# A change to a kernel

A Trainium2 kernel in raw Bass. Each change is traced through the code before it is run; then its result is given, and at the end why.

## The inputs

From the reference program:

~~~python
D_MODEL = 1024
BATCH = 1
SEQ = 256
DEPTH = 2
CHUNK = 64
D_MIX = D_MODEL
D_LRU = D_MIX // 2
LRU_BLOCKS = 8
LRU_BLOCK = D_LRU // LRU_BLOCKS
CONV_WIDTH = 4
LRU_C = 8.0
D_ATTN = D_MIX - D_LRU
HEAD_DIM = 64
N_Q_HEADS = D_ATTN // HEAD_DIM
N_KV_HEADS = 2
Q_PER_KV = N_Q_HEADS // N_KV_HEADS
D_KV = N_KV_HEADS * HEAD_DIM
WINDOW = 128
WINDOW_CHUNKS = WINDOW // CHUNK
BAND = WINDOW_CHUNKS * CHUNK
ROT_DIM = HEAD_DIM // 4
ROPE_THETA = 500000.0
MASK_VALUE = -1e30
OFF_GATE = D_LRU
OFF_Q = 2 * D_LRU
OFF_K = OFF_Q + D_ATTN
OFF_V = OFF_K + D_KV
D_IN = OFF_V + D_KV
D_FF = 2816
N_EXPERTS = 8
TOP_K = 2
D_FF_EXPERT = 2816
MOE_BLOCK = 256
N_DENSE = (DEPTH + 1) // 2
N_MOE = DEPTH // 2
DEEPNORM_ALPHA = (2 * DEPTH) ** 0.25
DEEPNORM_BETA = (8 * DEPTH) ** -0.25
LN_EPS = 1e-5
kernel_name = 'hybrid_rglru_swa_moe_deepnorm'
F32 = jnp.float32
~~~

The reference program's inputs, by name, type and shape:

~~~text
x: float32 [1, 256, 1024]
ln1_g: float32 [2, 1024]
ln1_b: float32 [2, 1024]
w_in: float32 [2, 1024, 1792]
conv_w: float32 [2, 4, 512]
conv_b: float32 [2, 512]
lru_wa: float32 [2, 8, 64, 64]
lru_ba: float32 [2, 512]
lru_wx: float32 [2, 8, 64, 64]
lru_bx: float32 [2, 512]
lru_lambda: float32 [2, 512]
attn_sink: float32 [2, 8]
w_out: float32 [2, 1024, 1024]
ln2_g: float32 [2, 1024]
ln2_b: float32 [2, 1024]
ffn_w_gate: float32 [1, 1024, 2816]
ffn_w_up: float32 [1, 1024, 2816]
ffn_w_down: float32 [1, 2816, 1024]
router_w: float32 [1, 1024, 8]
router_b: float32 [1, 8]
exp_w_gate: float32 [1, 8, 1024, 2816]
exp_w_up: float32 [1, 8, 1024, 2816]
exp_w_down: float32 [1, 8, 2816, 1024]
~~~

## The kernel

This version passes the check below. Parts that the changes do not touch are left out, as marked.

~~~python
from contextlib import ExitStack
import numpy as np
import concourse.bass as bass
from concourse import mybir
F32 = mybir.dt.float32
F32R = mybir.dt.float32r
I32 = mybir.dt.int32
U32 = mybir.dt.uint32
ALU = mybir.AluOpType
ACT = mybir.ActivationFunctionType
AX = mybir.AxisListType.X
P = 128
T = 256
NT = T // P
# ... lines 15 to 22 left out
NKV = 2
CH = 64
# ... lines 25 to 94 left out
class Steps:
    def __init__(self, eng, sem):
        self.eng, self.sem, self.base, self.k = eng, sem, 0, 0
    def link(self, ins):
        self.mark(ins)
        self.settle()
    def mark(self, ins):
        self.k += 1
        ins.then_inc(self.sem, 1)
    def settle(self):
        self.eng.wait_ge(self.sem, self.base + self.k)
def build(nc, W, x_d, par_d, wbd_d, gb_d, cst_d, rt_d, out_d):
    with ExitStack() as ctx:
        def sb(name, shape, dt=F32):
            return ctx.enter_context(nc.sbuf_tensor(name, shape, dt))
        def sem(name):
            return ctx.enter_context(nc.semaphore(name))
# ... lines 112 to 138 left out
        with nc.sbuf_tensor("scr", [P, 10384], F32) as scr:
# ... lines 140 to 142 left out
        S = sb("S", [P, NT, P])
# ... lines 144 to 171 left out
        qkv = region(6160, 1536, pat="p (t n) -> p t n", t=NT)
        kd = region(7696, 512, pat="p (t g n) -> p t g n", t=NT, g=NKV)
        pr = region(6160, 2048, pat="p (b r k) -> p b r k", b=4, r=4)
        gb = region(6160, 2048, pat="p (a n) -> p a n", a=2)
        qT = region(8208, 1024, pat="p (r t) -> p r t", r=4)
        ropa = region(8208, 320, pat="p (t h n) -> p t h n", t=NT, h=10)
        ropb = region(8528, 320, pat="p (t h n) -> p t h n", t=NT, h=10)
        kT = region(9232, 640, pat="p (g t) -> p g t", g=NKV)
        vo = region(9872, 256, pat="p (t n) -> p t n", t=NT)
        ve = region(10128, 256, pat="p (t n) -> p t n", t=NT)
# ... lines 182 to 218 left out
                tuple(a[:, 0:NT * FC].rearrange("p (t n) -> p t n", t=NT) for a in (yh, yl)))
        dump = raw[RING - 1][:, D:2 * D]
        y32 = raw[RING - 1][:, 0:512]
        bank = ctx.enter_context(nc.psum_tensor("bank", [P, 8, 512], F32))
        def piece_slot(s):
            if s < RAW:
                return raw[s][:, :]
            return spare[:, :] if s == RAW else xT[:, :, :].rearrange("p k t -> p (k t)")
        def low_slot(s):
            if s < RAW:
                return low[s][:, :]
            return low_spare[:, :] if s == RAW else low_xT[:, :]
        def low_of(p):
            return low_slot(place(p)[0])
        raw_in = [sem(f"raw_in{s}") for s in range(SLOTS)]
        first_half = sem("first_half")
        hi_rdy = sem("hi_rdy")
        lo_rdy = sem("lo_rdy")
        pool_lo = sem("pool_lo")
        used = sem("piece_used")
        x_in = [sem(f"x_in{t}") for t in range(NT)]
        ident_in = sem("ident_in")
        cs_in = sem("cs_in")
        par_in = sem("par_in")
        wbd_in = sem("wbd_in")
        gb_in = sem("gb_in")
        rt_in = sem("rt_in")
        warm_rdy = sem("warm_rdy")
        x_rdy = sem("x_rdy")
        xT_ps = sem("xT_ps")
        xTh_rdy = sem("xTh_rdy")
        xTl_rdy = sem("xTl_rdy")
        u_sb = sem("u_sb")
        uc_rdy = sem("uc_rdy")
        qkv_sb = sem("qkv_sb")
        gate_ps = sem("gate_ps")
        sig_rdy = sem("sig_rdy")
        gelu_rdy = sem("gelu_rdy")
        nsp_e = sem("nsp_e")
        nsp_rdy = sem("nsp_rdy")
        rope_rdy = sem("rope_rdy")
        qT_ps = sem("qT_ps")
        qT_sb = sem("qT_sb")
        at_rdy = sem("at_rdy")
        v_rdy = sem("v_rdy")
        sq_rdy = sem("sq_rdy")
        ylru_rdy = sem("ylru_rdy")
        yh_rdy = sem("yh_rdy")
        yl_rdy = sem("yl_rdy")
        s_ps = sem("s_ps")
        s_max = sem("s_max")
        s_exp = sem("s_exp")
        es_rdy = sem("es_rdy")
        y0_ps = sem("y0_ps")
        seed_rdy = sem("seed_rdy")
        res_rdy = sem("res_rdy")
        hT0_ps = sem("hT_ps_last_chunk_tile0")
        hTh0_rdy = sem("hTh_rdy_last_chunk_tile0")
# ... lines 277 to 282 stand in the diff
        p_rdy = sem("p_rdy")
        pt_ps = sem("pt_ps")
        pt_sb = sem("pt_sb")
        pt2_sb = sem("pt2_sb")
        o_ps = sem("o_ps")
        seeded = sem("seeded")
        seeded1 = sem("seeded1")
        rs_rdy = sem("rs_rdy")
        xc_rdy = sem("xc_rdy")
        xs_rdy = sem("xs_rdy")
        xb_rdy = sem("xb_rdy")
        var_rdy = sem("var_rdy")
        std_rdy = sem("std_rdy")
        gu0_ps = sem("gu0_ps")
        silu_rdy = sem("silu_rdy")
        h_rdy = sem("h_rdy")
        hT_ps = sem("hT_ps")
        hTh_rdy = sem("hTh_rdy")
        hTl_rdy = sem("hTl_rdy")
        lg_ps = sem("lg_ps")
        tw_in = sem("tw_in")
        tw_e = sem("tw_e")
        mk_rdy = sem("mk_rdy")
        pos_ps = sem("pos_ps")
        tab_rdy = sem("tab_rdy")
        order_rdy = sem("order_rdy")
        cnt_rdy = sem("cnt_rdy")
        cnt_ps = sem("cnt_ps")
        pool_step = sem("pool_step")
        freed = sem("narrow_piece_freed")
        xr_sb = sem("xr_sb")
        xg_sb = sem("xg_sb")
        hT_sb = sem("hT_sb")
        y_tail = sem("y_tail")
        ws_sb = sem("ws_sb")
        var_last = sem("var_last")
        wn_rdy = sem("wn_rdy")
        S_rdy = sem("S_rdy")
        xg_ps = sem("xg_ps")
        xgh_rdy = sem("xgh_rdy")
        xgl_rdy = sem("xgl_rdy")
        st_ps = sem("st_ps")
        st_sb = sem("st_sb")
        yl_sb = sem("yl_sb")
        sc_ps = sem("sc_ps")
        acc_rdy = sem("acc_rdy")
        dve_step = sem("dve_step")
        dve_tail = sem("dve_tail")
        out_done = sem("out_done")
        block = ctx.enter_context(nc.Block())
        SB = (0, 1, 7, 6)
        LB = (4, 5, 3, 2)
        def xbank(t, g):
            return 6 * t + g
        @block.sync
        def _(sp):
            sp.dma_start(x[:, 0, :], x_d[0]).then_inc(x_in[0], 16)
            sp.dma_start(raw[0][:, 0:HW], W[0][:, 0:HW]).then_inc(first_half, 16)
# ... lines 341 to 393 left out
        def _(pool):
# ... lines 395 to 403 left out
            def job_tables():
# ... lines 405 to 417 left out
                def total(dst, src, via):
                    link(G.tensor_tensor(via[:, :, 0:4], src[:, :, 0:4], src[:, :, 4:8], ALU.add))
# ... lines 420 to 479 left out
            for l in range(DEPTH):
# ... lines 481 to 486 left out
                pool.wait_ge(pt_ps, 4 * (l + 1))
# ... lines 488 to 504 left out
        def _(pe):
# ... lines 506 to 522 left out
            def keep_warm(n, b, src=ah[:, 4 * T:4 * T + 512]):
                for _ in range(n):
                    nc.tensor.matmul(bank[:, b, :], src[:, 0:P], src, start=True, stop=True)
# ... lines 526 to 531 left out
            def mixer(l):
# ... lines 533 to 559 left out
                        if k % 4 == 0:
                            piece(p, k // 4)
                        last = three(bank[:, b, t * 256:(t + 1) * 256], xTh[:, k, t * P:(t + 1) * P],
                                     xTl[:, k, t * P:(t + 1) * P], wh[:, k, :], wl[:, k, :], k == 0, k == KT - 1)
                        if t == NT - 1 and k % 4 == 3:
                            last.then_inc(used, 1)
                def gates(cp):
                    pe.wait_ge(wbd_in, 16 * (l + 1))
                    pe.wait_ge(uc_rdy, CT * l + 2 * cp + 2)
                    for g in range(2):
                        b = cp if g == 0 else 7 - cp
                        for c in range(2):
                            last = nc.tensor.matmul(bank[:, b, c * T:(c + 1) * T], wbd[:, g, 2 * cp + c, :],
                                                    uc[:, 2 * cp + c, :], start=True, stop=True)
                        last.then_inc(gate_ps, 1)
                if l == 0:
                    pe.wait_ge(warm_rdy, 1)
                    keep_warm(WARM["start"], 6, quiet)
                else:
                    keep_warm(WARM["dense"], 6)
                transpose_x(2 * l, 0)
                if l == 0:
                    keep_warm(WARM["x1"], 5, quiet)
                    queries(0, 0, range(2))
                    transpose_x(0, 1)
                    queries(0, 0, range(2, 4))
                    queries(0, 1)
                    queries(1, 0)
                    queries(1, 1)
                else:
                    queries(0, 0)
                    queries(1, 0, range(2))
                    transpose_x(2 * l, 1, (0,))
                    queries(1, 0, range(2, 3))
                    transpose_x(2 * l, 1, (1,))
                    queries(1, 0, range(3, 4))
                    queries(0, 1)
                    queries(1, 1)
                channels(p0 + 2, 0)
                channels(p0 + 3, 1)
                def heads(j):
                    return lambda t, k: (xTh[:, 2 * j + k, t * P:(t + 1) * P], xTl[:, 2 * j + k, t * P:(t + 1) * P])
                gates(0)
                for t in range(NT):
                    rows(p0 + 4, 4, t)
                gates(1)
                channels(p0 + 5, 5)
                pe.wait_ge(rope_rdy, l + 1)
                for b in range(2):
                    for r in range(2):
                        for t in range(NT):
                            last = nc.tensor.transpose(bank[:, 3 + b, r * T + t * P:r * T + (t + 1) * P],
                                                       qkv[:, t, (2 * b + r) * P:(2 * b + r + 1) * P], ident[:])
                    last.then_inc(qT_ps, 1)
                for g in range(NKV):
                    for t in range(NT):
                        last = nc.tensor.transpose(bank[:, 2, g * T + t * P:g * T + (t + 1) * P],
                                                   kd[:, t, g, :], ident[:])
# ... lines 618 to 630 stand in the diff
                                             qT[d, r, q * CH:(q + 1) * CH], kT[d, g, (q + 1) * CH:(q + 2) * CH],
                                             start=True, stop=True)
                        for s in range(2):
                            d = slice(s * HD, (s + 1) * HD)
                            last = nc.tensor.matmul(bank[64:128, SB[2 * t + s], r * P:(r + 1) * P],
                                                    qT[d, r, (q + 1) * CH:(q + 2) * CH],
                                                    kT[d, g, (q + 1) * CH:(q + 3) * CH], start=True, stop=True)
                            if r == 3 and t == 0:
                                last.then_inc(s_ps, 1)
                        if t:
                            for s in range(2):
                                d = slice(s * HD, (s + 1) * HD)
                                last = nc.tensor.matmul(bank[0:64, SB[2 * t + s], r * P + 64:(r + 1) * P],
                                                        qT[d, r, q * CH:(q + 1) * CH], kT[d, g, q * CH:(q + 1) * CH],
                                                        start=True, stop=True)
                                if r == 3:
                                    last.then_inc(s_ps, 1)
                pe.wait_ge(gelu_rdy, 2 * l + 1)
                pe.wait_ge(yl_rdy, 4 * l + 1)
                for t in range(NT):
                    down(p0 + 7, heads(0), True, False, t)
                def second(k, t, ns=(0, 1)):
                    piece(p0 + 8, k)
                    last = downmm((p0 + 8) % SPLIT, low_of(p0 + 8), k, heads(1)(t, k), False, False, t, ns)
                    if t == NT - 1 and 1 in ns:
                        last.then_inc(used, 1)
                def turn_p(b):
                    pe.wait_ge(p_rdy, 4 * l + b + 1)
                    for r in range(4):
                        last = nc.tensor.transpose(bank[:, SB[b], r * P:(r + 1) * P], pr[:, b, r, :], ident[:])
                    last.then_inc(pt_ps, 1)
                pe.wait_ge(yl_rdy, 4 * l + 2)
                second(0, 0)
                second(0, 1)
                second(1, 0)
                turn_p(0)
                turn_p(1)
# ... lines 668 to 673 stand in the diff
                            pe.wait_ge(pt2_sb if t else pt_sb, 2 * l + 2)
                        for half, v in ((0, ve), (1, vo)):
                            for s in range(2):
                                dst = bank[s * HD:(s + 1) * HD, g, :].rearrange("p (r t) -> p r t", r=2)
                                c0 = t * P + half * CH
                                last = nc.tensor.matmul(dst[:, :, c0:c0 + CH], v[:, t, g * HD:(g + 1) * HD],
                                                        pt[:, 2 * t + s, 2 * g:2 * g + 2, half * CH:(half + 1) * CH],
                                                        start=True, stop=True)
                    last.then_inc(o_ps, 1)
                second(1, 1, (1,))
                for t in range(NT):
                    pe.wait_ge(res_rdy, 4 * l + 2 * t + 2)
                    for j in range(2, 4):
                        pe.wait_ge(yl_rdy, 4 * l + j + 1)
                        down(p0 + 7 + j, heads(j), False, j == 3, t)
            def down(p, act_t, first, last_piece, t):
                for k in range(2):
                    piece(p, k)
                    last = downmm(p % SPLIT, low_of(p), k, act_t(t, k), first and k == 0, last_piece and k == 1, t)
                    if t == NT - 1:
                        last.then_inc(used, 1)
                if last_piece and t == 0:
                    last.then_inc(y0_ps, 1)
            def downmm(slot, wlow, k, parts, st, en, t, ns=(0, 1)):
                sh, sl = parts
                wh = whi[:, slot, k * HW:(k + 1) * HW]
                wl = wlow[:, k * HW:(k + 1) * HW]
                for n in ns:
                    nc.tensor.matmul(bank[:, 2 + 2 * t + n, :], sh, wh[:, n * 512:(n + 1) * 512], start=st, stop=False,
                                     skip_group_check=True)
                for n in ns:
                    nc.tensor.matmul(bank[:, 2 + 2 * t + n, :], sh, wl[:, n * 512:(n + 1) * 512], start=False,
                                     stop=False, skip_group_check=True)
                for n in ns:
                    last = nc.tensor.matmul(bank[:, 2 + 2 * t + n, :], sl, wh[:, n * 512:(n + 1) * 512], start=False,
                                            stop=en, skip_group_check=True)
                return last
            def gate_up(slot, wlow, half, k, th, tl, t, b):
                wh = whi[:, slot, k * 512:(k + 1) * 512]
                wl = wlow[:, k * 512:(k + 1) * 512]
                kk = 4 * half + k
                return three(bank[:, b, :], th[:, kk, t * P:(t + 1) * P], tl[:, kk, t * P:(t + 1) * P],
                             wh, wl, kk == 0, kk == KT - 1)
            def transpose_h(src, nt):
                for t in range(nt):
                    for k in range(2):
                        last = nc.tensor.transpose(bank[:, 6 + t, k * P:(k + 1) * P], src(t, k), ident[:])
                last.then_inc(hT_ps, 1)
            def dense():
                def gate_up_tile(i, half, t):
                    for k in range(4):
                        if k % 2 == 0:
                            piece(MIXP + i, k // 2)
                        last = gate_up((MIXP + i) % SPLIT, low_of(MIXP + i), half, k, xTh, xTl, t, t)
                        if i == 1 and t == 0:
                            if k == 1:
                                transpose_x(1, 1)
                            if k == 3:
# ... lines 732 to 1001 left out
        def _(act):
            act.dma_start(ident[:], cst_d[:, 0:P]).then_inc(ident_in, 16)
            def hi_half(p, h):
# ... lines 1005 to 1010 left out
                nc.scalar.activation(whi[:, p % SPLIT, h * HW:(h + 1) * HW], piece_slot(place(p)[0])[:, h * HW:(h + 1) * HW],
                                     ACT.Copy).then_inc(hi_rdy, 1)
            def hi(p):
                for h in range(2):
                    hi_half(p, h)
            def split_x(ph, t, groups=(0, 1)):
                for g in groups:
                    act.wait_ge(xT_ps, 4 * ph + 2 * t + g + 1)
                    nc.scalar.activation(xTh[:, 4 * g:4 * g + 4, t * P:(t + 1) * P],
                                         bank[:, xbank(t, g), :].rearrange("p (k t) -> p k t", k=4),
                                         ACT.Copy).then_inc(xTh_rdy, 1)
            def std(ph, then_hi):
                for t in range(NT):
# ... lines 1024 to 1031 left out
                    if ph == 2:
                        for g in range(2 - t):
                            act.wait_ge(xT_ps, 12 + 2 * t + g + 1)
                            nc.scalar.activation(xT[:, 4 * g:4 * g + 4, t * P:(t + 1) * P],
                                                 bank[:, xbank(t, g), :].rearrange("p (k t) -> p k t", k=4),
                                                 ACT.Copy).then_inc(xTa_rdy, 1)
            def mixer(l):
                p0 = l * (MIXP + FFP)
                if l == 0:
                    split_x(0, 0, (0,))
                    hi_half(0, 0)
                    split_x(0, 0, (1,))
                    hi_half(0, 1)
                    split_x(0, 1)
                    hi(1)
                    act.wait_ge(nsp_rdy, 1)
                    nc.scalar.activation(nsp[:, 2], nsp[:, 1], ACT.Exp, scale=-1.0).then_inc(nsp_e, 1)
                hi(p0 + 2)
                def rows_out(j, b, o):
                    act.wait_ge(used, 2 * (p0 + j + 1))
                    nc.scalar.activation(qkv[:, :, o * 256:(o + 1) * 256],
                                         bank[:, b, :].rearrange("p (t n) -> p t n", t=NT),
                                         ACT.Copy).then_inc(qkv_sb, 1)
                    hi(p0 + j + 3)
                def sigmoids(cp):
                    for g in range(2):
                        b = cp if g == 0 else 7 - cp
                        act.wait_ge(gate_ps, 4 * l + 2 * cp + g + 1)
                        for c in range(2):
                            o = TAPS * CT + (1 + g) * CT + 2 * cp + c
                            last = nc.scalar.activation(ri[:, g, 2 * cp + c, :], bank[:, b, c * T:(c + 1) * T],
                                                        ACT.Sigmoid, bias=par[:, l, o:o + 1])
                        last.then_inc(sig_rdy, 1)
                hi(p0 + 3)
                act.wait_ge(used, 2 * (p0 + 2))
                for t in range(NT):
                    nc.scalar.activation(qkv[:, t, 0:512], bank[:, 2 + t, :], ACT.Copy).then_inc(qkv_sb, 1)
                hi(p0 + 4)
                for j in range(2):
                    act.wait_ge(used, 2 * (p0 + j + 3))
                    nc.scalar.activation(up[:, 2 * j:2 * j + 2, TAPS:TAPS + T],
                                         bank[:, j, :].rearrange("p (c t) -> p c t", c=2), ACT.Copy).then_inc(u_sb, 1)
                    hi(p0 + 5 + j)
                sigmoids(0)
                rows_out(4, 4, 2)
                sigmoids(1)
                act.wait_ge(nsp_rdy, 2)
                act.wait_ge(sig_rdy, 4 * (l + 1))
                for g in range(2):
                    for c in (2 * g, 2 * g + 1):
                        nc.scalar.activation(avec[:, c, :], ri[:, 0, c, :], ACT.Exp, scale=nsp[:, 0, l, c:c + 1])
                    for c in (2 * g, 2 * g + 1):
                        last = nc.scalar.activation(tmp[:, c, :], ri[:, 0, c, :], ACT.Tanh,
                                                    scale=nsp[:, 1, l, c:c + 1])
                    last.then_inc(at_rdy, 1)
                nc.scalar.activation(junk[:, 7 + l:8 + l], ident[:, 0:1], ACT.Sqrt)
                def gelu(j):
                    act.wait_ge(used, 2 * (p0 + 6 + j))
                    nc.scalar.activation(gel[:, 2 * j:2 * j + 2, :],
                                         bank[:, 5 + j, :].rearrange("p (c t) -> p c t", c=2),
                                         ACT.Gelu_apprx_tanh).then_inc(gelu_rdy, 1)
                for g in range(2):
# ... lines 1094 to 1106 stand in the diff
                nc.scalar.activation(xTh[:, 2:4, :], tmp[:, 2:4, :], ACT.Copy).then_inc(yh_rdy, 1)
                hi(p0 + 8)
                for b in range(4):
                    act.wait_ge(s_max, 5 * l + b + 1)
                    for r in range(4):
                        n = 4 * b + r
                        last = nc.scalar.activation(pr[:, b, r, :], bank[:, SB[b], r * P:(r + 1) * P], ACT.Exp,
                                                    bias=sm[:, 1, n:n + 1], scale=0.125, accum_out=sm[:, 2, n:n + 1])
                    last.then_inc(s_exp, 1)
# ... lines 1116 to 1126 stand in the diff
                                         bank[:, g, :].rearrange("p (r t) -> p r t", r=2), ACT.Copy).then_inc(yh_rdy, 1)
                    hi_half(p0 + 10, g)
                hi(p0 + 11)
                nc.scalar.activation(junk[:, 2 * l:2 * l + 1], ident[:, 0:1], ACT.Sqrt)
                hi_half(p0 + 12, 0)
                std(2 * l, p0 + 12)
            def dense():
                def high_h(c):
                    act.wait_ge(hT_ps, c + 1)
                    nc.scalar.activation(hbuf[c % 2][0], bank[:, 6:8, 0:FC], ACT.Copy).then_inc(hTh_rdy, 1)
                def high_last(t):
                    if t == 0:
                        act.wait_ge(hT0_ps, 1)
                    else:
                        act.wait_ge(hT_ps, NCH)
                    nc.scalar.activation(hbuf[(NCH - 1) % 2][0][:, t, :], bank[:, 6 + t, 0:FC],
                                         ACT.Copy).then_inc(hTh_rdy if t else hTh0_rdy, 1)
                nc.scalar.activation(junk[:, 4:5], ident[:, 0:1], ACT.Silu)
                for i in range(FFP):
                    if i == 0:
                        act.wait_ge(gu0_ps, 1)
                        nc.scalar.activation(hs[:, 0, :], bank[:, 0, 0:FC], ACT.Silu).then_inc(silu_rdy, 1)
                    if i in H_AT:
                        c = H_AT[i]
                        if c:
                            act.wait_ge(hT_ps, c)
                        for t in range(0 if c else 1, NT):
                            if c == NCH - 1 and t == 0:
                                act.wait_ge(gu0_ps, 2)
                            else:
                                act.wait_ge(used, 2 * (MIXP + STEP[("B", c)] + 1))
                            nc.scalar.activation(hs[:, t, :], bank[:, t, 0:FC], ACT.Silu).then_inc(silu_rdy, 1)
                    if i in HT_AT:
                        high_h(HT_AT[i])
                    if i < NT:
                        act.wait_ge(x_rdy, 2 * (i + 1))
                        for n in range(2):
                            nc.scalar.activation(bank[:, 2 + 2 * i + n, :], x[:, i, n * 512:(n + 1) * 512], ACT.Copy,
                                                 scale=ALPHA).then_inc(seed_rdy, 1)
                    if i == T_MID:
                        high_last(0)
                    hi_half(MIXP + i + 2, 0)
                    if i == T_MID:
                        high_last(1)
                    if i < FFP - 1:
                        hi_half(MIXP + i + 2, 1)
                    if i == T_MID:
                        nc.scalar.activation(junk[:, 1:2], ident[:, 0:1], ACT.Sqrt)
                std(1, MIXP + FFP + 1)
            mixer(0)
            dense()
            mixer(1)
            nc.scalar.activation(junk[:, 6:7], ident[:, 0:1], ACT.Exp)
            act.wait_ge(tw_in, 1)
            nc.scalar.activation(tw[:, 1, :], tw[:, 0, :], ACT.Exp).then_inc(tw_e, 1)
            for t in range(NT):
                nc.scalar.activation(acc[:, t, :], x[:, t, :], ACT.Copy, scale=ALPHA).then_inc(acc0_rdy, 1)
            def rows_wide(J, n):
                for b in range(2):
                    act.wait_ge(xg_ps, 2 * J + b + 1)
                    nc.scalar.activation(xgh[:, 4 * b:4 * b + 4], bank[:, 4 + b, :].rearrange("p (k s) -> p k s", k=4),
                                         ACT.Copy).then_inc(xgh_rdy, 1)
            def rows_out(J):
                act.wait_ge(tab_rdy, 3)
                act.wait_ge(xg_ps, 2 * J + 1)
                nc.scalar.activation(xr, bank[:, 4, :], ACT.Copy).then_inc(xr_sb, 1)
            def rows_narrow(J):
                act.wait_ge(xg_ps, 2 * J + 2)
                nc.scalar.activation(xg[:].rearrange("p (n j) s -> p n j s", n=2),
                                     bank[:, 5, :].rearrange("p (j n s) -> p n j s", j=4, n=2),
                                     ACT.Copy).then_inc(xg_sb, 1)
            def expert_split(J, n, i, h):
# ... lines 1199 to 1202 left out
                nc.scalar.activation(whi[:, q % SPLIT, h * HW:(h + 1) * HW], piece_slot(home(J, i)[0])[:, h * HW:(h + 1) * HW],
                                     ACT.Copy).then_inc(hi_rdy, 1)
            def copy_ST(J, weighted=False):
                act.wait_ge(st_ps, J + 1)
                if weighted:
                    nc.scalar.activation(ws, bank[:, 7, NT * P:NT * P + 1], ACT.Copy).then_inc(ws_sb, 1)
                nc.scalar.activation(ST[:], bank[:, 7, 0:2 * P].rearrange("p (t n) -> p t n", t=NT),
                                     ACT.Copy).then_inc(st_sb, 1)
            def y_high(J, wide_before):
                if wide_before:
                    nc.scalar.activation(yh[:], bank[:, 2:4, :].rearrange("p b n -> p (b n)"), ACT.Copy).then_inc(yh_sb, 1)
                else:
                    nc.scalar.activation(yh[:, 0:512], bank[:, 2, :], ACT.Copy).then_inc(yh_sb, 1)
            def wide_job(J, n, first):
                def high_h(c):
                    act.wait_ge(hT_ps, NCH + J * NCH + c + 1)
                    nc.scalar.activation(hth[:, c % 2, :], bank[:, 6, 0:FC], ACT.Copy).then_inc(hTh_rdy, 1)
# ... lines 1220 to 1244 left out
            def narrow_job(J, n, wide_before, next_wide):
# ... lines 1246 to 1248 left out
                def turned(c):
                    act.wait_ge(hT_ps, J * NCH + (NCH + c + 1))
                    nc.scalar.activation(hT[:, c % 2, 0:P], bank[:, 6, 0:P], ACT.Copy).then_inc(hT_sb, 1)
# ... lines 1252 to 1287 left out
            for n in range(2):
                nc.scalar.activation(bank[:, LB[n], :], acc[:, 0, n * 512:(n + 1) * 512], ACT.Copy).then_inc(seeded, 1)
            act.wait_ge(freed, extra * FFP + NJ // 2 * FFP)
            act.wait_ge(ws_sb, extra + 1)
            nc.scalar.activation(y32, bank[:, 2, :], ACT.Copy, scale=ws).then_inc(y_tail, 1)
# ... lines 1293 to 1297 left out
            for n in range(2):
                act.wait_ge(xc_rdy, n + 1)
                nc.scalar.activation(acc[:, 0, n * 512:(n + 1) * 512], bank[:, LB[n], :], ACT.Copy,
# ... lines 1301 to 1305 left out
        def _(dve):
# ... lines 1307 to 1333 left out
            def residual(t):
                for y, at in halves(t):
                    V.scalar_tensor_tensor(y, x[:, t, at], ALPHA, y, ALU.mult, ALU.add).then_inc(res_rdy, 1)
# ... lines 1337 to 1390 left out
                V.tensor_scalar(nsp[:, 0], q, -1.0, None, ALU.mult).then_inc(nsp_rdy, 1)
            def mixer(l):
                p0 = l * (MIXP + FFP)
                pl = par[:, l, :]
                if l == 0:
                    V.memset(htl[:, :, :].bitcast(F32), 0.0).then_inc(warm_rdy, 1)
                    V.memset(eps[:], EPS).then_inc(eps_rdy, 1)
                V.memset(up[:, :, 0:TAPS], 0.0).then_inc(dve_step, 1)
                V.memset(kT[:, :, 0:CH], 0.0).then_inc(dve_step, 1)
                V.memset(ve[CH:P, 0, :], 0.0).then_inc(dve_step, 1)
                chain.k += 3
                dve.wait_ge(dve_step, chain.base + chain.k)
                if l == 0:
                    split_x(0, 0, (0,))
                    lo_half(0, 0)
                    split_x(0, 0, (1,))
                    lo_half(0, 1)
                    split_x(0, 1)
                    lo(1)
                    softplus()
                lo(p0 + 2)
                if l == 0:
                    softplus_series()
                sink = pl[:, CHANW:CHANW + 16]
                chain.mark(V.tensor_scalar(sm[:, 4, :], sink, -1.0, None, ALU.mult))
                lo(p0 + 3)
                lo(p0 + 4)
                for j in range(2):
                    dve.wait_ge(u_sb, 2 * l + j + 1)
                    for tap in range(TAPS):
                        for c in (2 * j, 2 * j + 1):
                            w = pl[:, tap * CT + c:tap * CT + c + 1]
                            src = up[:, c, 1 + tap:1 + tap + T]
                            if tap == 0:
                                V.tensor_scalar(uc[:, c, :], src, w, pl[:, TAPS * CT + c:TAPS * CT + c + 1],
                                                ALU.mult, ALU.add).then_inc(chain.sem, 1)
                                chain.k += 1
                            else:
                                dve.wait_ge(chain.sem, chain.base + chain.k - 1)
                                ins = V.scalar_tensor_tensor(uc[:, c, :], src, w, uc[:, c, :], ALU.mult, ALU.add)
                                if tap == TAPS - 1:
                                    ins.then_inc(uc_rdy, 1)
                                    if c % 2 == 0:
                                        dve.wait_ge(chain.sem, chain.base + chain.k)
                                else:
                                    ins.then_inc(chain.sem, 1)
                                    chain.k += 1
                    lo(p0 + 5 + j)
                if l == 0:
                    dve.wait_ge(cs_in, 16)
                dve.wait_ge(qkv_sb, 3 * (l + 1))
                heads = qkv[:, :, 0:10 * HD].rearrange("p t (h d) -> p t h d", h=10)
                for t in range(NT):
                    for a, dst in ((0, ropa), (1, ropb)):
                        tab = cs[:, t, a, :].unsqueeze(1).broadcast_to([P, 10, ROT])
                        link(V.tensor_tensor(dst[:, t], heads[:, t, :, 0:ROT], tab, ALU.mult))
                for t in range(NT):
                    link(V.tensor_tensor(heads[:, t, :, 0:8], ropa[:, t, :, 0:8], ropb[:, t, :, 8:16], ALU.subtract))
# ... lines 1449 to 1458 stand in the diff
                for g in range(2):
                    h = slice(2 * g, 2 * g + 2)
                    dve.wait_ge(at_rdy, 2 * l + g + 1)
                    link(V.tensor_tensor(ri[:, 0, h], avec[:, h], avec[:, h], ALU.mult))
                    V.scalar_tensor_tensor(tmp[:, h].rearrange("p c t -> p (c t)"),
                                           ri[:, 0, h].rearrange("p c t -> p (c t)"), 1.0,
                                           tmp[:, h].rearrange("p c t -> p (c t)"), ALU.add, ALU.mult).then_inc(v_rdy, 1)
                def low_y(g):
                    if g:
                        dve.wait_ge(yh_rdy, 3 * l + 1)
                    V.tensor_tensor(xTl[:, 2 * g:2 * g + 2, :], tmp[:, 2 * g:2 * g + 2, :],
                                    xTh[:, 2 * g:2 * g + 2, :].bitcast(F32), ALU.subtract).then_inc(yl_rdy, 1)
                def inputs(g):
                    h = slice(2 * g, 2 * g + 2)
                    dve.wait_ge(sq_rdy, 2 * l + g + 1)
                    link(V.tensor_tensor(ri[:, 1, h], ri[:, 1, h], ri[:, 0, h], ALU.mult))
                def scan(c):
                    chain.mark(V.tensor_tensor_scan(tmp[:, c, :], avec[:, c, :], ri[:, 1, c, :], 0.0, ALU.mult, ALU.add))
                def gated(g):
                    chain.settle()
                    dve.wait_ge(gelu_rdy, 2 * l + g + 1)
                    V.tensor_tensor(tmp[:, 2 * g:2 * g + 2, :], tmp[:, 2 * g:2 * g + 2, :], gel[:, 2 * g:2 * g + 2, :],
                                    ALU.mult).then_inc(ylru_rdy, 1)
                inputs(0)
                scan(0)
                scan(1)
# ... lines 1485 to 1495 stand in the diff
                        low_y(1)
                        lo_half(p0 + 8, 0)
                    sc = bank[:, SB[b], :].rearrange("p (r k) -> p r k", r=4)
                    dve.wait_ge(s_ps, 4 * l + b + 1)
                    if b < 2:
                        link(V.memset(sc[0:CH, :, CH:P], -8.0e30))
                    m = sm[:, 0, 4 * b:4 * b + 4]
                    link(V.tensor_reduce(m, sc, AX, ALU.max))
                    V.scalar_tensor_tensor(sm[:, 1, 4 * b:4 * b + 4], m, -0.125, sm[:, 4, 4 * b:4 * b + 4], ALU.mult,
                                           ALU.min).then_inc(s_max, 1)
                dve.wait_ge(s_max, 5 * l + 4)
                V.tensor_tensor(sm[:, 3, :], sink, sm[:, 1, :], ALU.add).then_inc(s_max, 1)
                lo_half(p0 + 8, 1)
                dve.wait_ge(es_rdy, l + 1)
                for heads_in in ((0, 1, 2), (3,)):
                    dve.wait_ge(s_exp, 4 * l + heads_in[-1] + 1)
                    cols = slice(4 * heads_in[0], 4 * heads_in[-1] + 4)
                    link(V.tensor_tensor(sm[:, 2, cols], sm[:, 2, cols], sm[:, 3, cols], ALU.add))
                    link(V.reciprocal(sm[:, 2, cols], sm[:, 2, cols]))
                    for b in heads_in:
# ... lines 1516 to 1526 stand in the diff
                    V.tensor_tensor(xTl[:, 4 + 2 * g:6 + 2 * g, :], bank[:, g, :].rearrange("p (r t) -> p r t", r=2),
                                    xTh[:, 4 + 2 * g:6 + 2 * g, :].bitcast(F32), ALU.subtract).then_inc(yl_rdy, 1)
                lo(p0 + 10)
                dve.wait_ge(used, 2 * (p0 + 9))
                residual(1)
                if l == 0:
                    lo_half(p0 + MIXP, 0)
                norm(2 * l, p0 + MIXP)
            def dense():
                def low_h(c):
                    dve.wait_ge(hTh_rdy, c + 1)
                    hh, hl = hbuf[c % 2]
                    V.tensor_tensor(hl, bank[:, 6:8, 0:FC], hh.bitcast(F32), ALU.subtract).then_inc(hTl_rdy, 1)
                def low_last(t):
                    if t == 0:
                        dve.wait_ge(hTh0_rdy, 1)
                    else:
                        dve.wait_ge(hTh_rdy, NCH)
                    hh, hl = hbuf[(NCH - 1) % 2]
                    V.tensor_tensor(hl[:, t, :], bank[:, 6 + t, 0:FC], hh[:, t, :].bitcast(F32),
                                    ALU.subtract).then_inc(hTl_rdy if t else hTl0_rdy, 1)
                for i in range(FFP):
                    tiles = [0] if i == 0 else [] if i not in H_AT else range(0 if H_AT[i] else 1, NT)
                    for t in tiles:
                        dve.wait_ge(silu_rdy, NT * H_AT.get(i, 0) + t + 1)
                        V.tensor_tensor(hs[:, t, :], hs[:, t, :], bank[:, t, FC:2 * FC], ALU.mult).then_inc(h_rdy, 1)
                    if i in HT_AT:
                        low_h(HT_AT[i])
                    if MIXP + i + 2 in POOL_PIECES:
                        continue
                    if i == T_MID:
                        low_last(0)
                    lo_half(MIXP + i + 2, 0)
                    if i == T_MID:
                        low_last(1)
                    lo_half(MIXP + i + 2, 1)
                norm(1, MIXP + FFP)
            mixer(0)
            dense()
            mixer(1)
            lo_half(STREAM, 0)
            dve.wait_ge(lg_ps, NT)
            dve.wait_ge(rt_in, 16)
            link(V.tensor_tensor(lg[:], bank[:, 3, 3 * NE:5 * NE].rearrange("p (t e) -> p t e", t=NT),
                                 rb.unsqueeze(1).broadcast_to([P, NT, NE]), ALU.add))
            for t in range(NT):
                chain.mark(V.max(mx8[:, t, :], lg[:, t, :]))
            chain.settle()
            for t in range(NT):
                chain.mark(V.max_index(ix8[:, t, :].bitcast(U32), mx8[:, t, :], lg[:, t, :]))
            chain.settle()
            V.tensor_tensor(tw[:, 0, :], mx8[:, :, 1], mx8[:, :, 0], ALU.subtract).then_inc(tw_in, 1)
            link(V.tensor_copy(ixf[:], ix8[:].bitcast(U32)))
            ids = iota[:, 0:NE].unsqueeze(1).unsqueeze(1).broadcast_to([P, 2, NT, NE])
            picks = ixf[:, :, 0:2].rearrange("p t a -> p a t").unsqueeze(3).broadcast_to([P, 2, NT, NE])
            link(V.tensor_tensor(oh[:], ids, picks, ALU.is_equal))
            V.tensor_tensor(mk[:], oh[:, 0], oh[:, 1], ALU.add).then_inc(mk_rdy, 1)
# ... lines 1584 to 1587 left out
            def tables():
# ... lines 1589 to 1594 left out
                for t in range(NT):
                    link(V.tensor_scalar(wt_e[:, t], oh[:, 0, t, :], tw[:, 2, t:t + 1], None, ALU.mult))
                    ins = V.scalar_tensor_tensor(wt_e[:, t], oh[:, 1, t, :], tw[:, 3, t:t + 1], wt_e[:, t],
                                                 ALU.mult, ALU.add)
                    if t == NT - 1:
                        ins.then_inc(cnt_rdy, 1)
                    else:
                        link(ins)
            def one_hot(places, n):
                for t in range(NT):
                    ins = V.tensor_scalar(S[:, t, 0:n], iota[:, 0:n], places[t], None, ALU.is_equal)
                ins.then_inc(S_rdy, 1)
# ... lines 1607 to 1725 left out
            for t in range(NT):
                dve.wait_ge(std_rdy, NT * 3 + t + 1)
                V.reciprocal(rstd[:, t:t + 1], rstd[:, t:t + 1]).then_inc(rs_rdy, 1)
                for n in range(2):
                    y = bank[:, LB[2 * t + n], :]
                    ins = V.scalar_tensor_tensor(y, y, mv[:, t, 0:1], gbx[:, 0, n * 512:(n + 1) * 512],
                                                 ALU.subtract, ALU.mult)
                    if t == 0:
                        ins.then_inc(xc_rdy, 1)
                    else:
                        chain.mark(ins)
# ... lines 1737 to 1823 left out
~~~

## The check

Each version is built for the chip and then run in the instruction-level simulator with its race detector on. The run must end, and the outputs must be finite and agree with the reference within bounds. A version can fail by a data race, a semaphore race, a deadlock, NaN or inf, wrong values, a read of memory that it has not written, or a refusal by the build. The simulator fills memory that was never written with NaN and refuses most reads of bytes that still belong to an earlier tile.

## Change 1, to the kernel above

~~~diff
--- before.py
+++ after.py
@@ -277,6 +277,7 @@
         hTl0_rdy = sem("hTl_rdy_last_chunk_tile0")
         eps_rdy = sem("eps_rdy")
         xTa_rdy = sem("xTa_rdy")
+        v_sb = sem("v_sb")
         xTb_rdy = sem("xTb_rdy")
         yh_sb = sem("yh_sb")
         acc0_rdy = sem("acc0_rdy")
@@ -618,13 +619,15 @@
                 last.then_inc(qT_ps, 1)
                 pe.wait_ge(sig_rdy, 4 * (l + 1))
                 channels(p0 + 6, 6)
-                pe.wait_ge(qT_sb, 3 * (l + 1))
+                pe.wait_ge(qT_sb, 3 * l + 2)
                 for t in range(NT):
                     if t:
                         pe.wait_ge(gelu_rdy, 2 * (l + 1))
                     q = 2 * t
                     for r in range(4):
                         g = r // 2
+                        if t == 0 and r == 2:
+                            pe.wait_ge(qT_sb, 3 * (l + 1))
                         for s in range(2):
                             d = slice(s * HD, (s + 1) * HD)
                             nc.tensor.matmul(bank[0:64, SB[2 * t + s], r * P:r * P + 64],
@@ -668,6 +671,7 @@
                 second(1, 1, (0,))
                 turn_p(2)
                 turn_p(3)
+                pe.wait_ge(v_sb, l + 1)
                 for g in range(NKV):
                     for t in range(NT):
                         if g == 0:
@@ -1094,13 +1098,12 @@
                     act.wait_ge(v_rdy, 2 * l + g + 1)
                     nc.scalar.activation(ri[:, 0, 2 * g:2 * g + 2], tmp[:, 2 * g:2 * g + 2], ACT.Sqrt).then_inc(sq_rdy, 1)
                 gelu(0)
-                for b in range(2):
-                    act.wait_ge(qT_ps, 3 * l + b + 1)
-                    nc.scalar.activation(qT[:, 2 * b:2 * b + 2, :], bank[:, 3 + b, :].rearrange("p (r t) -> p r t", r=2),
-                                         ACT.Copy).then_inc(qT_sb, 1)
                 act.wait_ge(qT_ps, 3 * l + 3)
                 nc.scalar.activation(kT[:, :, CH:CH + T], bank[:, 2, :].rearrange("p (g t) -> p g t", g=NKV),
                                      ACT.Copy).then_inc(qT_sb, 1)
+                for b in range(2):
+                    nc.scalar.activation(qT[:, 2 * b:2 * b + 2, :], bank[:, 3 + b, :].rearrange("p (r t) -> p r t", r=2),
+                                         ACT.Copy).then_inc(qT_sb, 1)
                 gelu(1)
                 nc.scalar.activation(junk[:, 9 + l:10 + l], ident[:, 0:1], ACT.Exp)
                 act.wait_ge(ylru_rdy, 2 * l + 2)
@@ -1116,11 +1119,15 @@
                     if b == 2:
                         act.wait_ge(s_max, 5 * l + 5)
                         nc.scalar.activation(sm[:, 3, :], sm[:, 3, :], ACT.Exp).then_inc(es_rdy, 1)
-                hi(p0 + 9)
+                act.wait_ge(qkv_sb, 3 * (l + 1))
+                nc.scalar.activation(vo[:], qkv[:, :, 640:768], ACT.Copy)
+                nc.scalar.activation(ve[0:CH, :, :], qkv[0:CH, :, 640:768], ACT.Copy)
+                nc.scalar.activation(ve[CH:P, 1, :], qkv[CH:P, 0, 640:768], ACT.Copy).then_inc(v_sb, 1)
                 for b in range(2):
                     act.wait_ge(pt_ps, 4 * l + b + 1)
                     nc.scalar.activation(pt[:, b], bank[:, SB[b], :].rearrange("p (r q) -> p r q", r=4),
                                          ACT.Copy).then_inc(pt_sb, 1)
+                hi(p0 + 9)
                 for g in range(2):
                     act.wait_ge(o_ps, 2 * l + g + 1)
                     nc.scalar.activation(xTh[:, 4 + 2 * g:6 + 2 * g, :],
@@ -1449,10 +1456,11 @@
                     link(V.tensor_tensor(heads[:, t, :, 8:16], ropa[:, t, :, 8:16], ropb[:, t, :, 0:8], ALU.add))
                     for g in range(NKV):
                         src = qkv[:, t, 512 + g * HD:512 + (g + 1) * HD].unsqueeze(1).broadcast_to([P, 2, HD])
-                        link(V.tensor_copy(kd[:, t, g, :].rearrange("p (a d) -> p a d", a=2), src))
-                link(V.tensor_copy(vo[:], qkv[:, :, 640:768]))
-                link(V.tensor_copy(ve[0:CH, :, :], qkv[0:CH, :, 640:768]))
-                V.tensor_copy(ve[CH:P, 1, :], qkv[CH:P, 0, 640:768]).then_inc(rope_rdy, 1)
+                        ins = V.tensor_copy(kd[:, t, g, :].rearrange("p (a d) -> p a d", a=2), src)
+                        if t == NT - 1 and g == NKV - 1:
+                            ins.then_inc(rope_rdy, 1)
+                        else:
+                            link(ins)
                 lo(p0 + 7)
                 dve.wait_ge(sig_rdy, 4 * (l + 1))
                 link(V.tensor_tensor(ri[:, 1], ri[:, 1], uc[:], ALU.mult))
@@ -1485,11 +1493,11 @@
                 inputs(1)
                 gated(0)
                 scan(2)
-                scan(3)
                 dve.wait_ge(ylru_rdy, 2 * l + 1)
                 dve.wait_ge(used, 2 * (p0 + 7))
                 link(V.tensor_copy(xTh[:, 0:2, :], tmp[:, 0:2, :]))
                 low_y(0)
+                scan(3)
                 gated(1)
                 for b in range(4):
                     if b == 1:
@@ -1516,11 +1524,10 @@
                         V.tensor_tensor(pr[:, b], pr[:, b],
                                         sm[:, 2, 4 * b:4 * b + 4].unsqueeze(2).broadcast_to([P, 4, P]),
                                         ALU.mult).then_inc(p_rdy, 1)
-                dve.wait_ge(pt_ps, 4 * l + 1)
-                residual(0)
                 for b in range(2, 4):
                     dve.wait_ge(pt_ps, 4 * l + b + 1)
                     V.tensor_copy(pt[:, b], bank[:, SB[b], :].rearrange("p (r q) -> p r q", r=4)).then_inc(pt2_sb, 1)
+                residual(0)
                 for g in range(2):
                     lo_half(p0 + 9, g)
                     dve.wait_ge(yh_rdy, 3 * l + 2 + g)
~~~

### Trace

1. The diff, hunk by hunk.
- Semaphores: adds `v_sb`.
- PE scores: the first `qT_sb` wait drops to `3 * l + 2`. A wait for `3 * (l + 1)` appears at t = 0, r = 2.
- PE output matmuls: adds `pe.wait_ge(v_sb, l + 1)` before `ve`/`vo` are read.
- ACT, q/k evacuation: `kT` (bank 2) goes first, then `qT` halves (banks 3, 4). The per-half `qT_ps` waits are gone.
- ACT, after the exponentials: three copies from `qkv[..., 640:768]` into `vo` and `ve`, the last incrementing `v_sb`. `hi(p0 + 9)` moves behind the `pt` copies.
- DVE rope: the three `vo`/`ve` copies are removed. The last `kd` copy increments `rope_rdy`.
- DVE scan: `scan(3)` moves behind `low_y(0)`.
- DVE after normalising: `residual(0)` moves behind the `pt` copies, and its `pt_ps` wait is removed.

2. PE scores. ACT increments `qT_sb` for `kT`, then `qT[0:2]`, then `qT[2:4]`. With l = 0 the values are 1, 2, 3; with l = 1 they are 4, 5, 6. PE at t = 0 passes on 2 (or 5) and uses r = 0, 1, which are `qT[:, 0:2]`, and `kT` with g = 0. Could r = 2 read an unwritten `qT`? The added wait stands at r = 2 before any matmul of that r, and requires 3 (or 6). At t = 1 the count is already met. The later matmuls at `bank[64:128, ...]` in the same r iteration also follow the wait. This closes.

3. ACT evacuation. Are banks 3 and 4 complete without their own waits? PE increments `qT_ps` after bank 3, after bank 4 and then after bank 2. ACT waits for `3 * l + 3` before the `kT` copy. The TensorE page states that matmuls complete in program order, so both halves are finished. Does writing `qT` (8208 to 9232) disturb `ropa`/`ropb` (8208 to 8848)? Their last readers on DVE are linked before `rope_rdy`, and the transposes behind `qT_ps` waited on `rope_rdy`. This closes too.

4. `rope_rdy`. For t = 0 both `kd` copies are linked. For t = 1, g = 0 is linked and g = 1 carries the increment. All earlier rope writes were settled by `link`. PE waits for `l + 1`, one increment per layer, so the count holds. PE reads only columns up to 512 of `qkv`, and `kd`. The former meaning "`vo` and `ve` are written" is now carried by `v_sb`.

5. `v_sb`. One increment per layer, and PE waits for `l + 1` before the first matmul that reads `ve` or `vo`. ACT reaches the copies after exponentials that need `s_max`, which needs only the score matmuls. No cycle arises: PE's `turn_p` needs `p_rdy`, which needs `s_exp` and `es_rdy`, all issued by ACT before the new copies. The memset of `ve[CH:P, 0, :]` is settled at the start of the mixer and is disjoint from the three writes. Together they cover both halves of `ve`, and `vo` fully.

6. The source of the new copies. Who owns the bytes of `qkv[:, :, 640:768]` when ACT reads them? `qkv = region(6160, 1536, ...)` puts t = 0 at 6160 to 6928 and t = 1 at 6928 to 7696. The v columns are therefore 6800 to 6928 and 7568 to 7696. `pr = region(6160, 2048, ...)` has four blocks of 512: b = 0 at 6160 to 6672, b = 1 at 6672 to 7184, b = 2 at 7184 to 7696, b = 3 at 7696 to 8208. So v of t = 0 lies inside `pr[:, 1]` at offset 128 to 256, which is r = 1. v of t = 1 lies inside `pr[:, 2]` at offset 384 to 512, which is r = 3.

7. Order on ACT. The loop `for b in range(4)` writes `pr[:, b, r, :]` with `ACT.Exp` for b = 0, 1, 2, 3. The added copies come after this loop. With l = 0, b = 1, r = 1 overwrites 6800 to 6928, and b = 2, r = 3 overwrites 7568 to 7696, both before `nc.scalar.activation(vo[:], qkv[:, :, 640:768], ACT.Copy)`. The added wait `qkv_sb >= 3 * (l + 1)` only proves that v was once there, and it was already satisfied before rope. The removed DVE copies ran before `rope_rdy`, hence before any exponential. The values arriving in `vo`/`ve` are therefore probabilities, not v. Wrong values are certain if the run reaches its end.

8. Is there another engine on those bytes? After `dve.wait_ge(s_exp, 4 * l + heads_in[-1] + 1)`, which is 3 for the group (0, 1, 2) at l = 0, DVE normalises in place through `V.tensor_tensor(pr[:, b], pr[:, b], ...).then_inc(p_rdy, 1)`. For b = 1 this writes 6672 to 7184, and for b = 2 it writes 7184 to 7696. ACT at that time is issuing the four exponentials of b = 3 and then the copies that read 6800 to 6928 and 7568 to 7696.

9. Does anything order these? DVE needs `s_exp` of 3, reached before b = 3 and before the copies, and `es_rdy`, incremented within b = 2. Neither waits for the copies. Between the b = 2 work and the copies ACT has no wait on `p_rdy`; its only waits are `s_max` for b = 3 and the old `qkv_sb` count. The first wait that could imply DVE's write, `pt_ps >= 4 * l + b + 1`, stands after the copies. `v_sb` orders ACT with PE only. So the DVE write and the ACT read of the same SBUF bytes are unordered in both directions. The architecture page says engines run in parallel and synchronise only through semaphores. This is a data race on every layer.

10. The copies also read what ACT's own exponentials wrote, without a wait on `s_exp`. The Trainium skill's VectorE page measures a stale ScalarE accumulator result used as the next `scale` operand without a semaphore; for a plain stream read at this distance it gives no figure. The fault in step 9 stands without this.

11. `pool.wait_ge(pt_ps, 4 * (l + 1))` precedes left-out lines, possibly the reuse of this region as `gb`. Those lines are not printed and are not used here.

12. DVE scan. `scan(2)` is marked, then the `xTh` copy is linked, `low_y(0)` reads `tmp[:, 0:2]`, and `scan(3)` writes `tmp[:, 3]`. `gated(1)` begins with `chain.settle()`, so it counts scan 3. `inputs(1)` has linked the addend. No overlap is found.

13. `residual(0)`. It modifies banks 2 and 3. PE's `second(1, 0)` is the last piece p0 + 8 write there and precedes `turn_p(0)`. DVE now comes after `pt_ps` of 4 per layer, a stronger wait than the removed one. PE needs `res_rdy` only after `o_ps`, and `pt2_sb` is incremented before the residual, so no cycle follows.

14. `hi(p0 + 9)` behind the `pt` copies. Those copies need `pt_ps`, which needs p0 + 8 and `p_rdy` but not piece p0 + 9. Its internal waits are left out, and the printed consumers show no cycle.

15. Ranking. The semaphore counts and reordered evacuations hold. The moved v copies fail twice: they read after `pr` has overwritten the aliased v columns, and DVE rewrites those same bytes with no order against the ACT read. The wrong values would show only at the final comparison. The unordered pair is met in layer 0 while the detector is on. The forecast is a data race between ACT's read of `qkv[..., 640:768]` and DVE's in-place write of `pr[:, 1]` and `pr[:, 2]`.

Verdict before the run: it fails with a data race (chance of passing: 2 in 100).

### Result

The version failed with a data race.

~~~text
RaceCondition: Single-core race (core 0)
READ(scr) without proper synchronization with prior op WRITE(scr) which is Activation instruction #61, but this READ is only synchronized with Activation instructions through #54.
Prior Instruction I-8967 : ACT Activation out=[dt.float32@scr_set+6800:[[10384, 128], [1, 128]], dt.float32@sm_set+37:[[80, 128], [1, 1]]] in=[dt.float32@bank_set+640:[[4096, 128], [1, 128]], dt.float32@sm_set+21:[[80, 128], [1, 1]], 0.125, 0] func=ActivationFunctionType.Exp 
Current Instruction I-8983 : ACT Activation wait:S[qkv_sb]>=3 out=[dt.float32@scr_set+9872:[[10384, 128], [1, 256]]] in=[dt.float32@scr_set+6800:[[10384, 128], [768, 2], [1, 128]], 0, 1, 0] func=ActivationFunctionType.Copy 
~~~

## Trying a fix

Step 7 found this fault. I-8967 is the exponential for b = 1, r = 1, writing scr 6800; I-8983 is the vo copy reading there. Its qkv_sb >= 3 proves nothing about that exponential. The copies must precede the exponentials and finish before pr reuses the bytes, which also removes step 9's pair.

~~~diff
--- before.py
+++ after.py
@@ -1110,4 +1110,9 @@
                 nc.scalar.activation(xTh[:, 2:4, :], tmp[:, 2:4, :], ACT.Copy).then_inc(yh_rdy, 1)
                 hi(p0 + 8)
+                act.wait_ge(qkv_sb, 3 * (l + 1))
+                nc.scalar.activation(vo[:], qkv[:, :, 640:768], ACT.Copy)
+                nc.scalar.activation(ve[0:CH, :, :], qkv[0:CH, :, 640:768], ACT.Copy)
+                nc.scalar.activation(ve[CH:P, 1, :], qkv[CH:P, 0, 640:768], ACT.Copy).then_inc(v_sb, 1)
+                act.wait_ge(v_sb, l + 1)
                 for b in range(4):
                     act.wait_ge(s_max, 5 * l + b + 1)
@@ -1120,8 +1125,4 @@
                         act.wait_ge(s_max, 5 * l + 5)
                         nc.scalar.activation(sm[:, 3, :], sm[:, 3, :], ACT.Exp).then_inc(es_rdy, 1)
-                act.wait_ge(qkv_sb, 3 * (l + 1))
-                nc.scalar.activation(vo[:], qkv[:, :, 640:768], ACT.Copy)
-                nc.scalar.activation(ve[0:CH, :, :], qkv[0:CH, :, 640:768], ACT.Copy)
-                nc.scalar.activation(ve[CH:P, 1, :], qkv[CH:P, 0, 640:768], ACT.Copy).then_inc(v_sb, 1)
                 for b in range(2):
                     act.wait_ge(pt_ps, 4 * l + b + 1)
~~~

The copies now read v while qkv still owns the columns, and the v_sb wait finishes them before any exponential writes pr or DVE normalises it. The count stays one per layer and is met by ACT's own copy, so no deadlock follows. Earlier users of the vo and ve bytes are ordered through qT_ps and rope_rdy. The remaining risk is a second fault in the reordered scan, residual or hi(p0 + 9), whose inner waits are left out. Chance of passing: 87 in 100.

The patched version passed the check.

The run confirms that the copies, placed before the exponentials and awaited through `v_sb`, leave no fault the check finds; it was not run on a chip. The patch cures the fault and keeps the move to ACT. It gives up placing the copies behind the exponentials. Whether the added `v_sb` wait on ACT is needed was not tested alone. The forecast's ordering of earlier users of the `vo` and `ve` bytes rests partly on left-out lines.

## Why change 1 failed

The rule that decides the case is that a copy must read its source while the source still owns the bytes, and that a read after a write needs a semaphore wait or an explicit drain even on one engine. The first half follows from the two `region` lines, the second from the message, and the VectorE page of the Trainium skill agrees. Before the change, DVE's copies ran ahead of `rope_rdy`, hence ahead of every exponential.

A chip would be harmed too: v is overwritten before it is copied, so the output matmuls get exponentials of scores, normalised by DVE or not yet, in place of v. A wait on `s_exp` would silence this pair but leave wrong values (not run).

The trace in hindsight. The forecast of a data race was right, though not its pair. Steps 6 and 7 decided it. Step 7 is loose in "therefore probabilities": by step 9 the copies may also meet exponentials that DVE has not normalised yet. The reported pair is the one step 10 set aside, ACT's own exponential against ACT's copy. Step 15 is wrong only as a forecast of the reported pair, where it names the race "between ACT's read of `qkv[..., 640:768]` and DVE's in-place write". The DVE pair of step 9 is real by the code but not shown by the run; the patched version lacks it.

Step 5 is false in "`s_max`, which needs only the score matmuls": from b = 1 on, DVE has also to run `low_y(1)`, which waits for `yh_rdy` at `3 * l + 1`. ACT raises that before the exponentials that write `pr`, so this wait makes no cycle. Step 13 rests on the unprinted `halves`, step 14 on the unprinted waits of `hi`.

To carry over. When a copy out of a shared scratch region is moved later or to another engine, compute its source offsets and compare them with every aliasing view whose writes come before the new place or are not ordered after the copy. A wait that proves the source was once filled does not prove it is still intact, and an earlier write by the same engine also needs a semaphore wait or an explicit drain.
